# A change to a kernel

A Trainium2 kernel in raw Bass. Each change is traced through the code before it is run; then its result is given, and at the end why.

## The inputs

From the reference program:

~~~python
D_MODEL = 2048
BATCH = 1
SEQ = 256
DEPTH = 1
D_HGRN = D_MODEL // 2
HGRN_HEAD_DIM = 128
HGRN_HEADS = D_HGRN // HGRN_HEAD_DIM
D_CONV = D_MODEL - D_HGRN
D_MIX = D_HGRN + D_CONV
CONV_WIDTH = 3
CHUNK = 64
D_FF = -(-8 * D_MODEL // (3 * 256)) * 256
EPS = 1e-6
SPLIT_SIZES = (D_HGRN, D_HGRN, D_HGRN, D_HGRN, D_HGRN, D_CONV, D_CONV, D_CONV)
D_IN_PROJ = sum(SPLIT_SIZES)
SPLIT_OFFSETS = [int(o) for o in np.cumsum(SPLIT_SIZES)[:-1]]
N_HEADS_MLA = 8
Q_LORA_RANK = 512
KV_LORA_RANK = 512
QK_NOPE_DIM = 128
QK_ROPE_DIM = 64
QK_HEAD_DIM = QK_NOPE_DIM + QK_ROPE_DIM
V_HEAD_DIM = 128
MLA_WIDTH = N_HEADS_MLA * V_HEAD_DIM
N_HEADS_SB = 8
SB_HEAD_DIM = 128
SB_WIDTH = N_HEADS_SB * SB_HEAD_DIM
D_FF_2 = -(-8 * D_MODEL // (3 * 256)) * 256
D_IN = Q_LORA_RANK + KV_LORA_RANK + QK_ROPE_DIM + 3 * SB_WIDTH + 2 * D_MODEL
Q_BLOCK = 128
ROPE_THETA = 10000.0
_drawn_inputs = setup_inputs
def setup_inputs(seed=0):
    out = dict(first_inputs(seed))
    for name, value in second_inputs(seed + 1).items():
        if name != "x":
            out[name + "_2"] = value
    return out
def setup_inputs(seed=0):
    import zlib
    import numpy as np
    out = dict(_drawn_inputs(seed))
    spreads = {}
    factors = {'hgrn_norm_w': 6.934,
     'ffn_norm_w': 4.356,
     'final_norm_w': 2.677,
     'g_norm1_2': 7.138,
     'g_norm2_2': 4.209,
     'g_q_latent_2': 8.0,
     'g_kv_latent_2': 8.0,
     'g_q_head_2': 8.0,
     'g_k_head_2': 8.0}
    for name, (base, spread) in spreads.items():
        noise = np.random.default_rng([zlib.crc32(name.encode()), seed]).standard_normal(out[name].shape)
        drawn = base * np.exp(spread * noise) if base else spread * noise
        out[name] = __import__('jax').numpy.asarray(drawn.astype(out[name].dtype))
    for name, factor in factors.items():
        out[name] = (out[name] * factor).astype(out[name].dtype)
    return out
~~~

## The kernel

This version passes the check below. Parts that the changes do not touch are left out, as marked.

~~~python
from contextlib import ExitStack
from dataclasses import dataclass
import numpy as np
import concourse.bass as bass
from concourse import mybir
P = 128
S = 256
D = 2048
KT = D // P
EPS = 1e-6
BIG = -1.0e30
ALU = mybir.AluOpType
ACT = mybir.ActivationFunctionType
F32 = mybir.dt.float32
F32R = mybir.dt.float32r
I32 = mybir.dt.int32
AX_X = mybir.AxisListType.X
RAW = 4
HL = 4
AHEAD = HL - 1
NSTAT = 320
SKEW = 4
SPARE = 4
WARM = 14
LIFE = 14
KB = 1024
VEC_COLS = (
# ... lines 28 to 31 left out
VEC_AT = {}
NVEC = 0
# ... lines 34 to 36 left out
PARTS = ((0, 6), (6, 11))
ADA_BATCHES = (range(8), range(8, 16), range(16, 20), range(20, 24))
XT_AT = (0, 2, 4, 6, 8, 10, 12, 16)
# ... lines 40 to 51 left out
    def add(kind, arg, name, nb, groups, lhs, kts=None):
        kts = kts or [4 * g + i for g in groups for i in range(4)]
        blocks.append(Block(kind, arg, name, nb, tuple(groups), lhs, tuple(kts), len(blocks)))
    def ffn(f, w_gu, w_dn, lhs):
        for part, (f0, f1) in enumerate(PARTS):
            for j in range(f0, f1):
                add("fgate", (f, j), w_gu, j, range(4), lhs)
                add("fup", (f, j), w_gu, 11 + j, range(4), lhs)
            for j in range(4):
                add("fdown", (f, part, j), w_dn, j, range(f0, f1), "a", list(range(4 * (f1 - f0))))
    at = {"q": 0, "ff": 2, "fb": 4, "i": 6, "gate": 8, "b": 10, "c": 12, "h": 14}
    for g in range(2):
        for kind in ("q", "ff", "fb", "i", "gate", "c", "h", "b"):
# ... lines 65 to 95 left out
        self.at = {(b.kind,) + b.arg: b for b in self.blocks}
# ... lines 97 to 132 left out
    def start_of(self, *key):
        b = self.at[key]
        return next(c for c, ch in enumerate(self.chunks) if ch[0] is b and ch[1] == 0)
# ... lines 136 to 180 left out
    def end(self, *key):
        return self.last[self.at[key].index, 1] + 1
    def begin(self, *key):
        return self.first[self.at[key].index]
    def buffers(self):
        self.buf, self.after, ring = {}, {}, []
# ... lines 187 to 214 left out
    def unit_free(self, u):
        if u in self.ada_base:
            return self.ada_base[u] + 1
        return self.split_at[self.last_chunk[u]] + 1
class Dry:
    def __getattr__(self, name):
        def op(*args, **kwargs):
            return self
        return op
class Counts:
    def __init__(self, sem):
        self.sem, self.sems = sem, {}
        self.value, self.n = {}, {}
        self.bank, self.banks = {}, 0
        self.real = False
    def of(self, name):
        if name not in self.sems:
            self.sems[name] = self.sem("s_" + name)
        return self.sems[name]
    def ev(self, name, *key):
        self.n[name] = self.n.get(name, 0) + 1
        if not self.real:
            assert (name,) + key not in self.value, (name, key)
            self.value[(name,) + key] = self.n[name]
        return self.of(name), 1
    def on(self, name, *key):
        if not self.real:
            return self.of(name), 1
        return self.of(name), self.value[(name,) + key]
    def again(self):
        self.real, self.n, self.banks = True, {}, 0
def two_block_kernel(nc, a, out):
    ctx = ExitStack()
    with ctx:
        def sem(name):
            return ctx.enter_context(nc.semaphore(name))
        pl = Plan({n: v.shape[0] for n, v in a.items()})
        bk = Counts(sem)
        ev, on = bk.ev, bk.on
        top = [nc.sbuf_base + (-nc.sbuf_base) % 64]
        def nbytes(shape):
            return int(np.prod(shape[1:])) * 4
        def at(name, shape, dt, offset):
            assert offset + nbytes(shape) <= nc.sbuf_usable_end, (name, offset)
            return nc.alloc_sbuf_tensor_at(name, shape, dt, offset=offset)
        def take(n):
            o = top[0]
            top[0] += n + (-n) % 64
            return o
        def new(name, shape, dt=F32):
            return at(name, shape, dt, take(nbytes(shape)))
        raw = [new(f"raw{i}", [P, 4, 512]) for i in range(RAW)]
        whi = [new(f"whi{i}", [P, 2, 512], F32R) for i in range(HL)]
        wlo = [new(f"wlo{i}", [P, 2, 512], F32R) for i in range(HL)]
        x_at = take(16 * KB)
        x = at("x", [P, 2, D], F32, x_at)
        hH = new("hH", [P, KT, S], F32R)
        hL = new("hL", [P, KT, S], F32R)
        ident = new("ident", [P, P])
        ones_r = new("ones_r", [P, P], F32R)
        sel = new("sel", [P, P])
        vec = new("vec", [P, NVEC])
        grope = new("grope", [P, 2, 64])
        cosd = new("cosd", [P, 2, 64])
        sind = new("sind", [P, 2, 64])
        kpe = new("kpe", [P, 2, 64])
        stat = new("stat", [P, NSTAT])
        adaF = new("adaF", [P, 96])
        posi = new("posi", [P, 2], I32)
        freq = new("freq", [P, 32])
        T = [new(f"tmp{i}", [P, 512]) for i in range(7)]
        ada_at = take(4 * KB)
        AD = [at(f"adacc{i}", [P, 512], F32, ada_at + 2 * KB * i) for i in range(2)]
        arena = top[0]
        mix_at = top[0]
        mH = new("mH", [P, KT, S], F32R)
        mL = new("mL", [P, KT, S], F32R)
        xT = at("xT", [P, KT, S], F32, mix_at)
        Qx = at("Qx", [P, 2, 1024], F32, x_at)
        Kx = at("Kx", [P, 2, 1024], F32, x_at + 8 * KB)
        qT = new("qT", [P, 1024])
        TA = new("TA", [P, 2048])
        TB = new("TB", [P, 1024])
        ST = new("ST", [P, 2, 4, P])
        sx_at = top[0]
        SX = new("SX", [P, 2, 4, P])
        KC = at("KC", [P, 1024], F32, sx_at)
        Vv = new("Vv", [P, 2, 512])
        Gg = new("Gg", [P, 2, 512])
        U = new("U", [P, 4, S + 2])
        msk = new("msk", [P, 7, P], I32)
        top[0] = arena
        aH_at = top[0]
        aH = new("aH", [P, 24, S], F32R)
        aL_at = top[0]
        aL = new("aL", [P, 24, S], F32R)
        for i, kt in enumerate((20, 0, 4, 8)[:SPARE]):
            whi.append(at(f"xhi{i}", [P, 2, 512], F32R, aH_at + kt * KB))
            wlo.append(at(f"xlo{i}", [P, 2, 512], F32R, aL_at + kt * KB))
        fwB = new("fwB", [P, D])
        gtB = new("gtB", [P, D])
        gT = new("gT", [P, 32])
        grow = nc.dram_tensor("grow", (2, D), F32, kind="Internal").ap()
        AUX = [new("aux", [P, 512]), T[4]] + AD
        FT = new("turned", [P, 2, 512])
        across = nc.dram_tensor("across", (2, 2, P, 512), F32, kind="Internal").ap()
        top[0] = arena
        r1 = top[0]
        qn = new("qn", [P, 8, S])
        kn = new("kn", [P, 8, S])
        qr = new("qr", [P, 8, S])
        kr = new("kr", [P, 4, S])
        vm = new("vm", [P, 2, 1024])
        yaH = at("yaH", [P, 8, S], F32R, r1)
        yaL = at("yaL", [P, 8, S], F32R, r1 + 8 * KB)
        ybH = at("ybH", [P, 8, S], F32R, r1 + 16 * KB)
        ybL = at("ybL", [P, 8, S], F32R, r1 + 24 * KB)
        ya_at = top[0]
        ya = new("ya", [P, 8, S])
        r3 = top[0]
        qs = new("qs", [P, 8, S])
        ks = new("ks", [P, 8, S])
        vs = new("vs", [P, 2, 1024])
        amask = new("amask", [P, 2, 384])
        late_part = new("late_part", [P, P])
        NS = [at(f"square{m}", [P, 512], F32, ya_at + 2 * KB * m) for m in range(2)]
        gl_at = [r1 + 32 * KB, ya_at, ya_at + 4 * KB] + [r3 + 4 * KB * i for i in range(5)]
        gl = [at(f"gl{i}", [P, 2, 512], F32, o) for i, o in enumerate(gl_at)]
        cqH = at("cqH", [P, 4, S], F32R, r3)
        cqL = at("cqL", [P, 4, S], F32R, r3 + 4 * KB)
        ckH = at("ckH", [P, 4, S], F32R, r3 + 8 * KB)
        ckL = at("ckL", [P, 4, S], F32R, r3 + 12 * KB)
        banks = [ctx.enter_context(nc.psum_tensor(f"bank{i}", [P, 512], F32)) for i in range(8)]
        halves = {"h1": (hH, hL), "mix": (mH, mL), "h2": (hH, hL), "a": (aH, aL), "h3": (hH, hL),
                  "cq": (cqH, cqL), "ck": (ckH, ckL), "ya": (yaH, yaL), "yb": (ybH, ybL), "me": (hH, hL),
                  "h4": (hH, hL)}
        def visit(v):
            return sem_visit, v + 1
        def acc(b, m):
            return banks[2 * (b.index % 2) + m]
        def summed(b, m):
            return acc(b, m)[:, :].rearrange("p (a b) -> p b a", b=2)
        def plain(t):
            return t.rearrange("p (b a) -> p b a", b=2)
        def acc_free(b, m):
            return sem_acc[2 * (b.index % 2) + m], 1
        def acc_read(b, m):
            return sem_acc[2 * (b.index % 2) + m], pl.acc_n[b.index, m] + 1
        def next_bank(e, *key):
            n = bk.banks
            bk.banks += 1
            bk.bank[key] = n
            if n >= 4:
                e.wait_ge(sem_side[n % 4], n // 4)
            return banks[4 + n % 4]
        def side(*key):
            return banks[4 + bk.bank.get(key, 0) % 4]
        def side_free(*key):
            return sem_side[bk.bank.get(key, 0) % 4], 1
        def side_read(*key):
            n = bk.bank.get(key, 0) if not bk.real else bk.bank[key]
            return sem_side[n % 4], n // 4 + 1
        def raw_here(u):
            return sem_raw[u % RAW], 16 * (u // RAW + 1)
        sem_visit = bk.of("visit")
        sem_acc = [sem(f"s_acc{i}") for i in range(4)]
        sem_side = [sem(f"s_side{i}") for i in range(4)]
        sem_raw = [sem(f"s_raw{i}") for i in range(RAW)]
        sem_first = [sem(f"s_first{i}") for i in range(5)]
        sem_xT = [sem(f"s_xT{i}") for i in range(7)]
        sem_x1, sem_vec, sem_late, sem_pos = sem("s_x1"), sem("s_vec"), sem("s_late"), sem("s_pos")
        sem_row, sem_gt = sem("s_row"), sem("s_gt")
        sem_away, sem_back = sem("s_away"), sem("s_back")
        sem_ident, sem_fw, sem_am, sem_out = sem("s_ident"), sem("s_fw"), sem("s_am"), sem("s_out")
        def vc(name, i=0, n=1):
            return vec[:, VEC_AT[name] + i:VEC_AT[name] + i + n]
        stat_n = [0]
        def cols(n):
            b = stat_n[0]
            stat_n[0] += n
            assert stat_n[0] <= NSTAT
            return b
        def sc(b, n=1):
            return stat[:, b:b + n]
        b_half, b_warm = cols(16), cols(1)
        b_c, b_e, b_lb, b_om = cols(16), cols(16), cols(16), cols(16)
        b_quad, ssq, b_r1, b_r2 = cols(4), cols(8), cols(2), cols(2)
        b_o, b_s = [cols(8), cols(8)], [cols(8), cols(8)]
        b_ss, b_mm, b_r3, b_r34 = cols(16), cols(4), cols(2), cols(2)
        b_A1, b_A2, b_r5, b_pf = cols(16), cols(16), cols(2), cols(2)
        b_li, b_lr = [cols(2), cols(2)], [cols(2), cols(2)]
        b_kss, b_qss = cols(2), cols(16)
        b_nr = {"q": cols(16), "k": cols(16)}
        b_ni = {k: cols(8) for k in (("q", 0), ("q", 1), ("k", 0), ("k", 1))}
        b_mx = [cols(6) for _ in range(3)]
        b_rr = cols(2)
        def f(ap):
            return ap.bitcast(F32)
        def v4(t):
            return t[:, :].rearrange("p (a b) -> p a b", a=4)
        def v8(t):
            return t[:, :].rearrange("p (a b) -> p a b", a=8)
        def by_token(ap):
            return ap.rearrange("p k (i t) -> p i k t", t=32)
        def in_turn(m):
            return FT[:, m, :].rearrange("p (i k t) -> p i k t", i=4, k=4)
        def tok_half(t3, m):
            return t3.rearrange("p (a b) -> p a b", a=4)[:, :, P * m:P * m + P]
        def pair_ap(t, base, n, h):
            ap = t[:, :, :]
            return bass.AP(tensor=ap.tensor, offset=ap.offset + base,
                           ap=[list(ap.ap[0]), [2 * h, n // (2 * h)], [1024 + h, 2], [1, h]])
        def narrow(t, side_by_side, lo):
            if not side_by_side:
                return t.rearrange("p (k n) -> p k n", n=64)
            return t.rearrange("p a b -> p (a b)").rearrange("p (k h n) -> p k h n", h=2, n=64)[:, :, lo, :]
        SQ = T + AD[:1]
        def ev_tmp(b, m):
            return T[2 * (b.index % 2) + m]
        def ffn_tmp(j, m):
            return T[2 * (j % 2) + m]
        H0 = [pl.end("fb", g) + 6 for g in range(2)]
        SELECT = pl.begin("ff", 0) + 9
        ROPE0 = pl.begin("fgate", 1, 8) + 4
        QR0 = pl.end("uqr")
        MLA0 = pl.begin("heads", "qs", 0) + 6
        SPLIT0 = MLA0 + 3 * 7 + 8
        SB0 = pl.end("heads", "ks", 1) + 4
        GT0 = {2: pl.end("sb", 0) + 2, 5: pl.ada_done[23] + 2}
        SK = pl.skew
        SLOTS = len(pl.visits) + 4
        blocks = pl.blocks
        def live(s):
            for b in blocks:
                t = s - pl.last[b.index, 1] - 1
                if 0 <= t < LIFE:
                    yield b, t
        def late0(b):
            return 5 if b.index == 0 else 0
        ups = [b for b in blocks if b.kind == "fup" and b.arg[1] + 1 not in (PARTS[0][1], PARTS[1][1])]
        def sent(b):
            return sem_away, 32 * (ups.index(b) + 1)
        def landed(b):
            return sem_back, 64 * (ups.index(b) + 1)
        def hlev(u):
            lev = (u - 3) // 3 - 1
            return lev if u % 3 == 0 and -1 <= lev <= 6 else None
        EVT = ("q", "h", "b")
        def ada_part(js):
            i = ADA_BATCHES.index(js)
            whole = kpe[:, :, :].rearrange("p a b -> p (a b)") if i == 0 else late_part[:, :]
            return whole[:, 64 * (i == 3):64 * (i == 3) + 16 * len(js)]
        def tensor_program(e):
            def turn(o, i, n=P):
                return e.transpose(o, i, ident[0:n, 0:n])
            def turn_tokens(b, m, key):
                t, o = ev_tmp(b, m), next_bank(e, *key)
                for k in range(4):
                    ins = turn(o[:, P * k:P * k + P], t[:, P * k:P * k + P])
                ins.then_inc(*ev("pe_turn", *key))
            def turn_pair(src, k0, key):
                o = next_bank(e, *key)
                for i in range(2):
                    for m in range(2):
                        ins = turn(o[:, P * (2 * i + m):P * (2 * i + m) + P], src(m)[:, P * (k0 + i):P * (k0 + i) + P])
                ins.then_inc(*ev("pe_turn", *key))
            def block_side(b, t):
# ... lines 482 to 492 left out
                elif kind == "out" and t in (2, 3):
                    e.wait_ge(*on("dve_x1", b.index, 1))
                    turn_pair(lambda m: x[:, m, :], 4 * b.arg[0] + 2 * (t - 2), (b.index, t - 2))
                elif kind == "fup" and t == 2 and b not in ups:
                    f_, j = b.arg
                    for m in range(2):
                        e.wait_ge(*acc_read(b, m))
                        o = next_bank(e, b.index, m)
                        for k in range(4):
                            ins = turn(o[:, P * k:P * k + P], ffn_tmp(j, m)[:, P * k:P * k + P])
                        ins.then_inc(*ev("pe_turn", b.index, m))
                elif kind == "latent" and t == 4:
# ... lines 505 to 581 left out
            def mla_head(h, t):
                if t == 0:
                    if h == 0:
                        e.wait_ge(*side_read("rope", "k", 1))
                        e.wait_ge(*side_read("rope", "q", 1))
                    o = next_bank(e, "mla", h, "score")
                    for lo, hi, qa, ke in ((0, 128, 0, 128), (128, 384, 128, 256)):
                        e.matmul(o[:, lo:hi], qn[:, h, qa:qa + P], kn[:, h, 0:ke], start=True, stop=False)
                        ins = e.matmul(o[:, lo:hi], qr[:, h, qa:qa + P], kr[:, h // 2, 0:ke], start=False, stop=True)
                    ins.then_inc(*ev("pe_head", "mla", h, "score"))
                else:
                    values(h, vm, "mla", t, on("dve_head", "mla", h, "p"))
            def sb_head(h, t):
                if t == 0:
                    if h == 0:
                        e.wait_ge(*side_read(pl.at["heads", "ks", 1].index, 1))
                    o = next_bank(e, "sb", h, "score")
                    e.matmul(o[:, 0:P], qs[:, h, 0:P], ks[:, h, 0:P], start=True, stop=True)
                    e.matmul(o[:, P:384], qs[:, h, P:S], ks[:, h, :], start=True, stop=True).then_inc(
                        *ev("pe_head", "sb", h, "score"))
                else:
                    values(h, vs, "sb", t, on("dve_head", "sb", h, "p"))
# ... lines 604 to 641 left out
            def norm_first(w, m, p):
                y, c0 = T[2 * m + p // 2], S * (p % 2)
                if p < 2:
                    e.wait_ge(*on("dve_norm", w, m, "y0", p))
                elif p == 2:
                    e.wait_ge(*on("act_norm", w, m, "y1"))
                o = next_bank(e, "norm", w, m, p)
                turn(o[:, 0:P], y[:, c0:c0 + P])
                turn(o[:, P:S], y[:, c0 + P:c0 + S]).then_inc(*ev("pe_norm", w, m, p))
            def norm_rest(w, j, p):
                if p == 0:
                    e.wait_ge(*on("act_norm", w, j, "rest"))
                    e.wait_ge(*on("dve_norm", w, j, "rest"))
                o = next_bank(e, "norm", w, j, p)
                for i in range(2):
                    for m in range(2):
                        c0 = S * p + P * i
                        ins = turn(o[:, P * (2 * i + m):P * (2 * i + m) + P], T[2 * (j - 2) + m][:, c0:c0 + P])
                ins.then_inc(*ev("pe_norm", w, j, p))
            def amid(v):
                for w, v0 in enumerate(SK):
                    k = v - v0
                    if k == 7:
                        norm_first(w, 0, 2)
                        norm_first(w, 0, 3)
                    elif k in (11, 12):
                        norm_first(w, 1, 2 * (k - 11))
                        norm_first(w, 1, 2 * (k - 11) + 1)
                    elif 14 <= k <= 17:
                        norm_rest(w, 2 + (k - 14) // 2, (k - 14) % 2)
            def left_here(b, i, ci, m):
# ... lines 673 to 683 left out
                elif b.kind == "fdown" and b.arg[2] == 0 and i == 0 and kt % 4 == 0 and m == 0:
                    up = pl.at["fup", b.arg[0], PARTS[b.arg[1]][0] + kt // 4]
                    for m_ in range(2):
                        e.wait_ge(*(on("dve_aL", up.index, m_) if up in ups else side_read(up.index, m_)))
                elif (b.kind == "latent" and b.arg == (0,) or b.kind == "fgate" and b.arg == (2, 0)) and (
                        i == 0 or (kt, m) == (1, 1)):
# ... lines 690 to 705 left out
            def pairs(w, i):
                return w[:, i, :].rearrange("p (b a) -> p a b", b=2)
# ... lines 708 to 748 left out
        def scalar_program(e):
            def cast(c):
# ... lines 751 to 754 left out
                if c == 0:
                    for k in range(2):
                        e.wait_ge(sem_first[k], 16)
                        e.copy(whi[i][:, k:k + 1, :], raw[0][:, k:k + 1, :]).then_inc(*ev("act_hi", c, k))
                        feature(1 + k)
                    return
# ... lines 761 to 764 left out
                if b.kind == "kpe":
                    for k, w in enumerate((whi, wlo)):
                        e.copy(narrow(w[i][:, :, :], True, 0), narrow(raw[u % RAW][:, k, :], False, 0)).then_inc(
                            *ev("act_hi", c, k))
                    return
                e.copy(whi[i][:, :, :], raw[u % RAW][:, 2 * hf:2 * hf + 2, :]).then_inc(*ev("act_hi", c, 0))
            def feature(kt):
                if kt in XT_AT:
                    e.wait_ge(sem_xT[XT_AT.index(kt)], 16)
                e.activation(hH[:, kt, :], xT[:, kt, :], ACT.Copy, bias=0.0, scale=vc("attn_norm_w", kt)).then_inc(
                    *ev("act_h1", kt))
            def scaled_high(hi, key, k0, gname):
                o = side(*key)
                e.wait_ge(*on("pe_turn", *key))
                for i in range(2):
                    ins = e.activation(hi[:, k0 + i, :], o[:, S * i:S * i + S], ACT.Copy, bias=0.0, scale=vc(gname, k0 + i))
                ins.then_inc(*ev("act_half", *key))
            def block_side(b, t):
# ... lines 783 to 800 left out
                elif kind in ("q", "h") and t == 2:
                    for m in range(2):
                        e.wait_ge(*on("pe_turn", b.index, m))
                        d = tok_half(qT[:, :], m) if kind == "q" else U[:, :, 1 + P * m:1 + P * m + P]
                        e.copy(d, v4(side(b.index, m))).then_inc(*side_free(b.index, m))
                elif kind in ("ff", "fb") and t in (2, 3):
                    m, z = t - 2, int(kind == "ff")
# ... lines 808 to 812 left out
                elif kind == "b" and t == 3:
                    g = b.arg[0]
                    for m in range(2):
                        e.wait_ge(*side_read(b.index, m))
                        e.copy(mH[:, 8 + 4 * g:12 + 4 * g, P * m:P * m + P], v4(T[5 + m])).then_inc(
                            *ev("act_half", b.index, m))
                elif kind == "out" and t == 1:
                    j = b.arg[0]
                    for m in range(2):
                        e.wait_ge(*on("dve_x1", b.index, m))
                        e.activation(acc(b, m)[:, :], x[:, m, 512 * j:512 * j + 512], ACT.Square, bias=0.0, scale=1.0,
                                     accum_out=sc(ssq + 4 * m + j)).then_inc(*acc_free(b, m))
                elif kind == "out" and t in (2, 3):
                    scaled_high(hH, (b.index, t - 2), 4 * b.arg[0] + 2 * (t - 2), "ffn_norm_w")
                elif kind == "fgate" and t == 0:
                    f_, j = b.arg
                    e.wait_ge(*visit(end))
                    if b.arg == (1, 0):
                        e.wait_ge(*on("pool_pow", "r2"))
                    for m in range(2):
                        e.activation(plain(ffn_tmp(j, m)[:, :]), summed(b, m), ACT.Sigmoid, bias=0.0,
                                     scale=sc(b_r2 + m) if f_ == 1 else 1.0).then_inc(*ev("act_sig", b.index, m))
                elif kind == "fup" and t == 3 and b in ups:
                    for m in range(2):
                        e.wait_ge(*on("dve_turned", b.index, m))
                        for q in range(4):
                            for i in range(4):
                                ins = e.copy(FT[32 * q:32 * q + 32, m, P * i:P * i + P],
                                             ffn_tmp(b.arg[1], m)[32 * i:32 * i + 32, P * q:P * q + P])
                        ins.then_inc(*ev("act_moved", b.index, m))
                elif kind == "fup" and t == 11 and b in ups:
                    f_, j = b.arg
                    k0 = 4 * (j - PARTS[j >= 6][0])
                    for m in range(2):
                        e.wait_ge(*on("act_moved", b.index, m))
                        e.copy(by_token(aH[:, k0:k0 + 4, P * m:P * m + P]), in_turn(m)).then_inc(
                            *ev("act_half", b.index, m))
                elif kind == "fup" and t == 2 and b not in ups:
                    f_, j = b.arg
                    k0 = 4 * (j - PARTS[j >= 6][0])
                    for m in range(2):
                        e.wait_ge(*on("pe_turn", b.index, m))
                        e.copy(aH[:, k0:k0 + 4, P * m:P * m + P], v4(side(b.index, m))).then_inc(
                            *ev("act_half", b.index, m))
                elif kind == "fdown" and b.arg[:2] == (1, 1) and b.arg[2] < 3 and t == 1:
                    j = b.arg[2]
                    for m in range(2):
                        o = acc(b, m)[:, :]
                        e.wait_ge(*on("dve_fin", j, m, "s"))
                        e.activation(o, T[5 + m][:, :], ACT.Square, bias=0.0, scale=1.0, accum_out=sc(b_ss + 8 * m + j)).then_inc(
                            *ev("act_fin", j, m))
                        e.wait_ge(*on("dve_fin", j, m, "x"))
                        e.wait_ge(*on("act_fin", j, m))
                        e.activation(o, x[:, m, 512 * j:512 * j + 512], ACT.Square, bias=0.0, scale=1.0,
                                     accum_out=sc(b_ss + 8 * m + 4 + j)).then_inc(*acc_free(b, m))
                elif kind == "latent" and t == 0:
                    e.wait_ge(*visit(end))
                    for m in range(2):
                        e.copy(plain(ev_tmp(b, m)[:, :]), summed(b, m)).then_inc(*ev("act_evac", b.index, m))
                    for m in range(2):
                        e.wait_ge(*on("act_evac", b.index, m))
# ... lines 874 to 884 left out
                elif kind == "kpe" and t == 0:
                    e.wait_ge(*visit(end))
                    e.copy(ev_tmp(b, 0)[:, 0:S], acc(b, 0)[:, 0:S]).then_inc(*acc_free(b, 0))
                elif kind == "kpe" and t == 2:
                    e.wait_ge(*side_read(b.index))
# ... lines 890 to 893 left out
                elif kind in ("vs", "uv") and t == 0:
                    e.wait_ge(*visit(end))
                    d, n = (vs if kind == "vs" else vm), b.arg[0]
                    for m in range(2):
                        e.copy(plain(d[:, m, 512 * n:512 * n + 512]), summed(b, m)).then_inc(*acc_free(b, m))
                elif kind == "uqr" and t == 0:
                    e.wait_ge(*visit(end))
                    for m in range(2):
                        e.copy(plain(AD[m][:, :]), summed(b, m)).then_inc(*acc_free(b, m))
                elif kind == "uqr" and t == 1:
                    for m in range(2):
# ... lines 905 to 907 left out
                elif kind == "nope" and t == 0:
                    e.wait_ge(*visit(end))
                    for m in range(2):
                        e.copy(plain(ev_tmp(b, m)[:, :]), summed(b, m)).then_inc(*acc_free(b, m))
                elif kind == "nope" and t == 1:
                    for m in range(2):
# ... lines 914 to 926 left out
                elif kind == "heads" and t == 0:
                    e.wait_ge(*visit(end))
                    for m in range(2):
                        e.copy(plain(ev_tmp(b, m)[:, :]), summed(b, m)).then_inc(*acc_free(b, m))
                elif kind == "heads" and t == 2:
                    d, n = (qs if b.arg[0] == "qs" else ks), b.arg[1]
                    for m in range(2):
                        e.wait_ge(*on("pe_turn", b.index, m))
                        e.copy(d[:, 4 * n:4 * n + 4, P * m:P * m + P], v4(side(b.index, m))).then_inc(
                            *side_free(b.index, m))
                elif kind == "gl" and t == (3 if b.arg[0] == 3 else 0):
# ... lines 938 to 946 left out
                elif kind == "sb" and t in (2, 3):
                    m, j = t - 2, b.arg[0]
                    e.wait_ge(*on("pe_turn", b.index, m))
                    e.copy(hH[:, 4 * j:4 * j + 4, P * m:P * m + P], v4(side(b.index, m))).then_inc(
                        *ev("act_half", b.index, m))
                elif kind == "out2" and b.arg[0] < 3 and t == 1:
# ... lines 953 to 957 left out
            def hgrn(g, u):
                lev = hlev(u)
                if lev == -1:
                    for m in range(2):
                        e.wait_ge(*on("pe_hgrn", g, -1, m))
                        e.copy(ST[:, m, :, :], v4(side("lev", g, -1, m))).then_inc(*side_free("lev", g, -1, m))
                elif u == 4:
                    e.copy(KC[:, :], pair_ap(Kx, 0, 1024, 1)).then_inc(*ev("act_kc", g, 0))
                elif hlev(u - 1) is not None and hlev(u - 1) < 6:
                    lev = hlev(u - 1)
                    e.wait_ge(*on("pe_hgrn", g, lev, 1))
                    e.wait_ge(*on("dve_hgrn", g, lev, "u4"))
                    e.copy(KC[:, :], pair_ap(Kx, 0, 1024, 2 << lev)).then_inc(*ev("act_kc", g, lev + 1))
                elif u in (27, 28):
                    z = u - 27
                    e.wait_ge(*on("pe_sx", g, z))
                    e.copy(SX[:, z, :, :], v4(side("sx", g, z))).then_inc(*side_free("sx", g, z))
                elif u in (29, 30):
                    m = u - 29
# ... lines 977 to 981 left out
            def mla_head(h, t):
                s, k = T[4 + h % 3], b_mx[h % 3]
                if t == 1:
                    e.wait_ge(*on("dve_head", "mla", h, "max"))
                    e.activation(s[:, 0:P], s[:, 0:P], ACT.Exp, bias=sc(k), scale=1.0, accum_out=sc(k + 2))
                    e.activation(s[:, P:384], s[:, P:384], ACT.Exp, bias=sc(k + 1), scale=1.0,
                                 accum_out=sc(k + 3)).then_inc(*ev("act_head", "mla", h, "exp"))
                elif t == 6:
                    e.wait_ge(*on("pe_head", "mla", h, "y"))
                    e.copy(ya[:, h, :], side("mla", h, "y")[:, 0:S]).then_inc(*side_free("mla", h, "y"))
            def sb_head(h, t):
                s, l = T[4 + h % 3][:, 0:384], T[h % 2][:, 0:384]
                if t == 1:
                    e.wait_ge(*side_read("sb", h, "score"))
                    e.activation(l, s, ACT.Sigmoid, bias=0.0, scale=-1.0).then_inc(*ev("act_head", "sb", h, "l"))
                    e.activation(s, s, ACT.Sigmoid, bias=0.0, scale=1.0).then_inc(*ev("act_head", "sb", h, "beta"))
                elif t == 6:
                    e.wait_ge(*on("pe_head", "sb", h, "y"))
                    e.copy(ybH[:, h, :], side("sb", h, "y")[:, 0:S]).then_inc(*ev("act_half", "sb", h))
            def turned_weights(key, h):
                e.wait_ge(*on("pe_head", key, h, "turn"))
                e.copy(T[4 + h % 3][:, 0:384], side(key, h, "turn")[:, 0:384]).then_inc(*side_free(key, h, "turn"))
            def side_work(s):
                for b, t in live(s):
# ... lines 1006 to 1024 left out
                for which, base in (("q", QR0 + 11), ("k", QR0 + 23)):
                    if s in (base, base + 1):
# ... lines 1027 to 1029 left out
                        if which == "q":
# ... lines 1031 to 1033 left out
                            e.copy(d[0:64, :, 0, :], o[0:64])
                            e.copy(d[64:128, :, 1, :], o[64:128]).then_inc(*side_free("rope", which, m))
                        else:
                            e.copy(kr[:, :, sl], o).then_inc(*side_free("rope", which, m))
                for h in range(8):
                    for key, base, head in (("mla", MLA0, mla_head), ("sb", SB0, sb_head)):
# ... lines 1040 to 1044 left out
                if 0 <= s - SPLIT0 < 4:
                    i = s - SPLIT0
                    if i == 0:
                        e.wait_ge(*on("pe_head", "mla", 7, "y"))
                        e.wait_ge(*side_read("mla", 7, "y"))
                    e.copy(yaH[:, 2 * i:2 * i + 2, :], ya[:, 2 * i:2 * i + 2, :]).then_inc(*ev("act_half", "ya", i))
                for w, v0 in enumerate(SK):
                    boundary(w, s - v0)
# ... lines 1053 to 1079 left out
                def y1(m):
                    e.wait_ge(*on("pool_pow", "norm", w, m))
                    e.activation(T[2 * m + 1][:, :], x[:, m, 512:1024], ACT.Copy, bias=0.0, scale=sc(b_r + m)).then_inc(
                        *ev("act_norm", w, m, "y1"))
                def shifted(key, aux, k0, n, second=False):
                    o = side("norm", w, *key)
                    e.wait_ge(*on("pe_norm", w, *key))
                    for i in range(int(second), 2):
                        sl = slice(n * i, n * i + n)
                        ins = e.activation(aux[:, sl], o[:, sl], ACT.Identity, bias=adaF[:, sh + k0 + i:sh + k0 + i + 1],
                                           scale=sc(b_A + k0 + i))
                    ins.then_inc(*side_free("norm", w, *key))
                def rest_y(j):
                    if j == 3:
                        e.wait_ge(*on("pe_norm", w, 1, 3))
                    e.activation(T[2 * (j - 2)][:, :], x[:, 0, 512 * j:512 * j + 512], ACT.Copy, bias=0.0,
                                 scale=sc(b_r)).then_inc(*ev("act_norm", w, j, "rest"))
# ... lines 1097 to 1139 left out
        def vector_program(e):
# ... lines 1141 to 1160 left out
            def feature(kt):
                e.wait_ge(*on("act_h1", kt))
                e.scalar_tensor_tensor(hL[:, kt, :], xT[:, kt, :], vc("attn_norm_w", kt), f(hH[:, kt, :]), ALU.mult,
                                       ALU.subtract).then_inc(*ev("dve_h1", kt))
            def scaled_low(hi, lo, key, k0, gname):
                o = side(*key)
                e.wait_ge(*on("act_half", *key))
                for i in range(2):
                    ins = e.scalar_tensor_tensor(lo[:, k0 + i, :], o[:, S * i:S * i + S], vc(gname, k0 + i),
                                                 f(hi[:, k0 + i, :]), ALU.mult, ALU.subtract)
                ins.then_inc(*side_free(*key))
            def mean(key, o, n, div):
                e.tensor_scalar(sc(o, n), sc(o, n), 1.0 / div, EPS, ALU.mult, ALU.add).then_inc(*ev("dve_mean", *key))
# ... lines 1174 to 1199 left out
                def add(o, i, name):
                    e.tensor_tensor(o, o, i, ALU.add).then_inc(*ev("dve_x0", name))
# ... lines 1202 to 1225 left out
            def block_side(b, t):
# ... lines 1227 to 1301 left out
                elif kind == "fgate" and t == 0:
# ... lines 1303 to 1307 left out
                    for m in range(2):
                        d, o = plain(ffn_tmp(j, m)[:, :]), summed(b, m)
                        e.wait_ge(*on("act_sig", b.index, m))
                        if f_ == 1:
                            e.scalar_tensor_tensor(d, o, sc(b_rr + m), d, ALU.mult, ALU.mult).then_inc(*acc_free(b, m))
                        else:
                            e.tensor_tensor(d, o, d, ALU.mult).then_inc(*acc_free(b, m))
                elif kind == "fup" and t == 0:
                    f_, j = b.arg
                    e.wait_ge(*visit(end))
                    for m in range(2):
                        e.wait_ge(*acc_read(pl.at["fgate", f_, j], m))
                        if b not in ups:
                            d = plain(ffn_tmp(j, m)[:, :])
                            e.tensor_tensor(d, summed(b, m), d, ALU.mult).then_inc(*acc_free(b, m))
                            continue
                        if ups.index(b):
                            e.wait_ge(*on("dve_aL", ups[ups.index(b) - 1].index, m))
                        for i in range(2):
                            s = ffn_tmp(j, m)[:, S * i:S * i + S].rearrange("p (k q c) -> p k q c", k=2, q=4)
                            d = FT[:, m, :].rearrange("p (q k c) -> p k q c", q=4, k=4)[:, 2 * i:2 * i + 2, :, :]
                            o = acc(b, m)[:, :].rearrange("p (k q c i) -> p i k q c", k=2, q=4, i=2)[:, i, :, :, :]
                            ins = e.tensor_tensor(d, o, s, ALU.mult)
                        ins.then_inc(*acc_free(b, m))
                elif kind == "fup" and t == 1 and b in ups:
                    for m in range(2):
                        e.wait_ge(*acc_read(b, m))
                        e.transpose(ffn_tmp(b.arg[1], m)[:, :], FT[:, m, :]).then_inc(*ev("dve_turned", b.index, m))
                elif kind == "fup" and t == 12 and b in ups:
                    f_, j = b.arg
                    k0 = 4 * (j - PARTS[j >= 6][0])
                    for m in range(2):
                        hi, lo = (by_token(w[:, k0:k0 + 4, P * m:P * m + P]) for w in (aH, aL))
                        e.wait_ge(*on("act_half", b.index, m))
                        e.tensor_tensor(lo, in_turn(m), f(hi), ALU.subtract).then_inc(*ev("dve_aL", b.index, m))
                elif kind == "fup" and t == 3 and b not in ups:
                    f_, j = b.arg
                    k0 = 4 * (j - PARTS[j >= 6][0])
                    for m in range(2):
                        sl = slice(P * m, P * m + P)
                        e.wait_ge(*on("act_half", b.index, m))
                        e.tensor_tensor(aL[:, k0:k0 + 4, sl], v4(side(b.index, m)), f(aH[:, k0:k0 + 4, sl]),
                                        ALU.subtract).then_inc(*side_free(b.index, m))
                elif kind == "fdown" and b.arg[:2] == (1, 0) and t == 0:
                    j = b.arg[2]
                    e.wait_ge(*visit(end))
                    for m in range(2):
                        d = x[:, m, 512 * j:512 * j + 512]
                        e.tensor_tensor(plain(d), plain(d), summed(b, m), ALU.add).then_inc(*acc_free(b, m))
                elif kind == "fdown" and b.arg[:2] == (1, 1) and b.arg[2] < 3 and t == 0:
# ... lines 1358 to 1434 left out
                elif kind == "mla" and t == 0:
                    j = b.arg[0]
                    e.wait_ge(*visit(end))
                    for m in range(2):
                        if m == 0:
                            e.wait_ge(*acc_read(pl.at["gl", j], 1))
                        e.tensor_tensor(plain(ffn_tmp(j, m)[:, :]), summed(b, m), plain(gl[j][:, m, :]), ALU.mult).then_inc(
                            *acc_free(b, m))
                elif kind == "sb" and t == 0:
# ... lines 1444 to 1465 left out
            def final_norm(b, m):
                j = b.arg[2]
                d, s, sl = x[:, m, 512 * j:512 * j + 512], T[5 + m][:, :], slice(512 * j, 512 * j + 512)
                e.tensor_tensor(plain(s), plain(d), summed(b, m), ALU.add).then_inc(*ev("dve_fin", j, m, "s"))
                e.wait_ge(*on("dve_fin", j, m, "s"))
                e.tensor_tensor(d, s, fwB[:, sl], ALU.mult).then_inc(*ev("dve_fin", j, m, "x"))
# ... lines 1472 to 1485 left out
            def rotate(o, src, aux, m, heads, key):
                def part(ap, i):
                    return ap[:, :, 32 * i:32 * i + 32]
                if key == ("k", 0):
                    e.wait_ge(*on("dve_rope", "tables"))
                for i in range(2):
                    sn = sind[:, m, 32 * i:32 * i + 32].unsqueeze(1).to_broadcast([P, heads, 32])
                    e.tensor_tensor(part(aux, i), part(src, 1 - i), sn, ALU.mult)
                e.tensor_tensor(o, src, cosd[:, m, :].unsqueeze(1).to_broadcast([P, heads, 64]), ALU.mult).then_inc(
                    *ev("dve_rope", key, "cos"))
                e.wait_ge(*on("dve_rope", key, "cos"))
                e.tensor_tensor(o, o, aux, ALU.add).then_inc(*ev("dve_rope", key, "done"))
            def rope_tables(k):
                A, K = T[5][:, 0:P], T[6][:, 0:P]
# ... lines 1500 to 1586 left out
            def carry(g, lev, t4, z, half, tz, name):
                h, n2, cur = 1 << lev, 512 >> lev, (TA, TB)[lev % 2]
                tv = cur[:, 0:2048 >> lev].rearrange("p (z n two) -> p z n two", z=2, two=2)
                o = t4[:, z, :].rearrange("p (n two i) -> p n two i", two=2, i=h)[:, :, half, :]
                d = tv[:, tz, :, 1 - half].unsqueeze(2).to_broadcast([P, n2, h])
                if lev:
                    e.wait_ge(*on("dve_hgrn", g, lev - 1, name))
                elif t4 is Qx:
                    e.wait_ge(*on("dve_hgrn", g, "q", z))
                e.tensor_tensor(o, o, d, ALU.mult).then_inc(*ev("dve_hgrn", g, lev, name))
            def pick(g, lev, m):
                e.wait_ge(*on("pe_hgrn", g, lev, m))
                if lev == 0:
                    e.wait_ge(*side_read("lev", g, -1, m))
                    e.wait_ge(sem_late, 32)
                mk = msk[:, lev, :].unsqueeze(1).to_broadcast([P, 4, P])
                e.copy_predicated(ST[:, m, :, :], mk, v4(side("lev", g, lev, m))).then_inc(*side_free("lev", g, lev, m))
# ... lines 1604 to 1641 left out
            def gate_row(part):
                e.wait_ge(*on("dve_ada", 8 if part == 2 else 20, "done"))
                e.transpose(gT[:, :], adaF[:, 32 * (part // 2):32 * (part // 2) + 32]).then_inc(*ev("dve_gt", part))
# ... lines 1645 to 1690 left out
                def add(m):
                    e.wait_ge(*visit(pl.last[b.index, m]))
                    if w == 0:
                        final_norm(b, m)
                    else:
                        gated_add(b, 2, 3, m)
# ... lines 1697 to 1712 left out
                def y0(m):
                    e.wait_ge(*on("pool_pow", "norm", w, m))
                    for i in range(2):
                        sl = slice(S * i, S * i + S)
                        e.tensor_scalar(T[2 * m][:, sl], x[:, m, sl], sc(b_r + m), None, ALU.mult).then_inc(
                            *ev("dve_norm", w, m, "y0", i))
                def halved(key, aux, k0, tl, n):
                    z = aux[:, 0:2 * n].rearrange("p (a b) -> p a b", a=2)
                    hi, lo = hH[:, k0:k0 + 2, tl], hL[:, k0:k0 + 2, tl]
                    e.wait_ge(*side_read("norm", w, *key))
                    e.tensor_copy(hi, z).then_inc(*ev("dve_norm", w, *key, "hi"))
                    e.wait_ge(*on("dve_norm", w, *key, "hi"))
                    e.tensor_tensor(lo, z, f(hi), ALU.subtract).then_inc(*ev("dve_norm", w, *key, "lo"))
                def piece(m, p):
                    halved((m, p), AUX[p], 2 * p, slice(P * m, P * m + P), P)
                def rest_y(j):
                    if j == 3:
                        e.wait_ge(*on("pe_norm", w, 1, 3))
                    e.tensor_scalar(T[2 * (j - 2) + 1][:, :], x[:, 1, 512 * j:512 * j + 512], sc(b_r + 1), None,
                                    ALU.mult).then_inc(*ev("dve_norm", w, j, "rest"))
# ... lines 1733 to 1834 left out
            def power(o, i, n, *key):
                e.wait_ge(*on("dve_mean", *key))
                e.tensor_tensor(sc(o, n), sc(i, n), sc(b_half, n), ALU.pow).then_inc(*ev("pool_pow", *key))
# ... lines 1838 to 1857 left out
            def load_xT(i):
                sl = slice(XT_AT[i], XT_AT[i + 1])
                e.dma_start(xT[:, sl, :], a["xT"][:, sl, :]).then_inc(sem_xT[i], 16)
# ... lines 1861 to 1892 left out
            def after(s):
                return next(u for u in range(RAW, len(pl.units)) if pl.unit_free(u - RAW) >= s)
# ... lines 1895 to 1933 left out
            def _(e):
                tensor_program(e)
            @block.scalar
            def _(e):
                scalar_program(e)
            @block.vector
            def _(e):
                vector_program(e)
            @block.gpsimd
            def _(e):
                gpsimd_program(e)
            @block.sync
            def _(e):
                sync_program(e)
NBLOCKS = {"w_in": 16, "w_out": 4, "w_gu": 22, "w_down": 4, "w_ada": 24, "w_in2a": 2, "w_in2b": 14, "w_kpe": 1,
           "w_uq": 3, "w_ukv": 4, "w_mla": 4, "w_sb": 4, "w_out2": 4, "w_gu2": 22, "w_down2": 4}
def kernel(**inputs):
    import concourse.bacc as _bacc
    from concourse.bass_utils import run_bass_kernel_spmd as _run
    arrays = layout(inputs)
    nc = _bacc.Bacc("TRN2", target_bir_lowering=False, num_devices=1)
    out = declare(nc, arrays)
    two_block_kernel(nc, *out)
    r = _run(nc, [{f"in_{n}_dram": v for n, v in arrays.items()}], core_ids=[0])
    return r.results[0]["out_0_dram"]
def declare(nc, arrays):
    a = {}
    for name, v in arrays.items():
        a[name] = nc.dram_tensor(f"in_{name}_dram", v.shape, mybir.dt.from_np(v.dtype), kind="ExternalInput").ap()
    a["x"] = a["x"].rearrange("(m p) d -> p m d", p=P)
    o = nc.dram_tensor("out_0_dram", (1, S, D), F32, kind="ExternalOutput").ap()
    return a, o.rearrange("o (m p) d -> p (o m) d", p=P)
def layout(inputs):
    i = {k: np.asarray(v) for k, v in inputs.items()}
    def units(w):
        k, n = w.shape
        u = w.reshape(k // 512, 4, P, n // 512, 512).transpose(3, 0, 2, 1, 4)
        return np.ascontiguousarray(u).reshape(-1, P, 2048)
    def feat(v):
        return np.ascontiguousarray(v.reshape(-1, P).T)
# ... lines 1974 to 2020 left out
~~~

## The check

Each version is built for the chip and then run in the instruction-level simulator with its race detector on. The run must end, and the outputs must be finite and agree with the reference within bounds. A version can fail by a data race, a semaphore race, a deadlock, NaN or inf, wrong values, a read of memory that it has not written, or a refusal by the build. The simulator fills memory that was never written with NaN and refuses most reads of bytes that still belong to an earlier tile.

## Change 1, to the kernel above

~~~diff
--- before.py
+++ after.py
@@ -282,7 +282,9 @@
         adaF = new("adaF", [P, 96])
         posi = new("posi", [P, 2], I32)
         freq = new("freq", [P, 32])
+        t_at = top[0]
         T = [new(f"tmp{i}", [P, 512]) for i in range(7)]
+        T2 = [at(f"two{i}", [P, 2, 512], F32, t_at + 4 * KB * i) for i in range(2)]
         ada_at = take(4 * KB)
         AD = [at(f"adacc{i}", [P, 512], F32, ada_at + 2 * KB * i) for i in range(2)]
         arena = top[0]
@@ -317,7 +319,6 @@
         grow = nc.dram_tensor("grow", (2, D), F32, kind="Internal").ap()
         AUX = [new("aux", [P, 512]), T[4]] + AD
         FT = new("turned", [P, 2, 512])
-        across = nc.dram_tensor("across", (2, 2, P, 512), F32, kind="Internal").ap()
         top[0] = arena
         r1 = top[0]
         qn = new("qn", [P, 8, S])
@@ -384,7 +385,6 @@
         sem_xT = [sem(f"s_xT{i}") for i in range(7)]
         sem_x1, sem_vec, sem_late, sem_pos = sem("s_x1"), sem("s_vec"), sem("s_late"), sem("s_pos")
         sem_row, sem_gt = sem("s_row"), sem("s_gt")
-        sem_away, sem_back = sem("s_away"), sem("s_back")
         sem_ident, sem_fw, sem_am, sem_out = sem("s_ident"), sem("s_fw"), sem("s_am"), sem("s_out")
         def vc(name, i=0, n=1):
             return vec[:, VEC_AT[name] + i:VEC_AT[name] + i + n]
@@ -452,10 +452,9 @@
         def late0(b):
             return 5 if b.index == 0 else 0
         ups = [b for b in blocks if b.kind == "fup" and b.arg[1] + 1 not in (PARTS[0][1], PARTS[1][1])]
-        def sent(b):
-            return sem_away, 32 * (ups.index(b) + 1)
-        def landed(b):
-            return sem_back, 64 * (ups.index(b) + 1)
+        MOVES = tuple((q, i) for q in range(4) for i in range(4))
+        def moved(b, q, i):
+            return FT[32 * q:32 * q + 32, :, P * i:P * i + P], T2[b.arg[1] % 2][32 * i:32 * i + 32, :, P * q:P * q + P]
         def hlev(u):
             lev = (u - 3) // 3 - 1
             return lev if u % 3 == 0 and -1 <= lev <= 6 else None
@@ -832,19 +831,19 @@
                     for m in range(2):
                         e.activation(plain(ffn_tmp(j, m)[:, :]), summed(b, m), ACT.Sigmoid, bias=0.0,
                                      scale=sc(b_r2 + m) if f_ == 1 else 1.0).then_inc(*ev("act_sig", b.index, m))
-                elif kind == "fup" and t == 3 and b in ups:
-                    for m in range(2):
-                        e.wait_ge(*on("dve_turned", b.index, m))
-                        for q in range(4):
-                            for i in range(4):
-                                ins = e.copy(FT[32 * q:32 * q + 32, m, P * i:P * i + P],
-                                             ffn_tmp(b.arg[1], m)[32 * i:32 * i + 32, P * q:P * q + P])
-                        ins.then_inc(*ev("act_moved", b.index, m))
-                elif kind == "fup" and t == 11 and b in ups:
+                elif kind == "fup" and 2 <= t < 8 and b in ups:
+                    if t == 2:
+                        for m in range(2):
+                            e.wait_ge(*on("dve_turned", b.index, m))
+                    for q, i in MOVES[3 * t - 6:3 * t - 3]:
+                        ins = e.copy(*moved(b, q, i))
+                    if t == 7:
+                        ins.then_inc(*ev("act_moved", b.index))
+                elif kind == "fup" and t == 8 and b in ups:
                     f_, j = b.arg
                     k0 = 4 * (j - PARTS[j >= 6][0])
-                    for m in range(2):
-                        e.wait_ge(*on("act_moved", b.index, m))
+                    e.wait_ge(*on("act_moved", b.index))
+                    for m in range(2):
                         e.copy(by_token(aH[:, k0:k0 + 4, P * m:P * m + P]), in_turn(m)).then_inc(
                             *ev("act_half", b.index, m))
                 elif kind == "fup" and t == 2 and b not in ups:
@@ -1333,7 +1332,7 @@
                     for m in range(2):
                         e.wait_ge(*acc_read(b, m))
                         e.transpose(ffn_tmp(b.arg[1], m)[:, :], FT[:, m, :]).then_inc(*ev("dve_turned", b.index, m))
-                elif kind == "fup" and t == 12 and b in ups:
+                elif kind == "fup" and t == 9 and b in ups:
                     f_, j = b.arg
                     k0 = 4 * (j - PARTS[j >= 6][0])
                     for m in range(2):
~~~

### Trace

1. Hunks in order.
- Hunk 1: `t_at` marks the base of `T`. New tensors `T2[0..1]`, shape [128, 2, 512] fp32, lie at `t_at + 4 KB * i` over `T[0..3]`.
- Hunks 2 and 3: the DRAM tensor `across` and the semaphores `sem_away`, `sem_back` go.
- Hunk 4: `sent` and `landed` go. `MOVES` (16 pairs) and `moved` arrive, with destination `FT` and source `T2[j % 2]`, both m in one copy.
- Hunk 5, ScalarE: 32 copies at t=3 become 16 copies over t=2..7. `act_moved` fires once, at t=7. The `aH` copy moves from t=11 to t=8.
- Hunk 6, VectorE: the `aL` subtraction moves from t=12 to t=9.

2. Do the aliases cover the right bytes? Each `T[i]` takes 512 × 4 = 2048 bytes, a multiple of 64, so `T[i]` sits at `t_at + 2048 i`. `T2[0]` covers bytes 0..4095, which are `T[0]` and `T[1]`. `T2[1]` covers 4096..8191, which are `T[2]` and `T[3]`. `ffn_tmp(j, m)` is `T[2 * (j % 2) + m]`, so `T2[j % 2][:, m, :]` holds the same bytes. `at` does not move `top`, so no space is added.

3. Who writes those bytes under the name `two0` or `two1`? No instruction does. The writer is `e.transpose(ffn_tmp(b.arg[1], m)[:, :], FT[:, m, :])`, under `tmp0..3`, and it writes all 128 partitions and 512 columns at the same address. The bytes are therefore written before the read, which waits on `dve_turned`. `two0` is allocated over the bytes of `tmp0..1`, and the check refuses most reads of bytes that still belong to an earlier tile. Whether that refusal tracks names in a raw kernel with fixed offsets, the Trainium skill does not say. One printed case reads across names: `Qx` and `Kx` lie over `x`, and `xT` lies over `mH`, but their writers are partly left out. This stays an open risk rather than a shown fault.

4. Does any removed name remain in use? No printed line calls `sent`, `landed` or `across`. The passing code already did the moves on ScalarE, and the diff does not touch `sync_program`, which is partly left out.

5. Do the slices cover all 16 moves? t=2 gives [0:3], t=3 [3:6], t=4 [6:9], t=5 [9:12], t=6 [12:15], and t=7 gives [15:18], which is the single move (3, 3). The total is 15 + 1 = 16, and `ins` is bound at t=7. Each source [32, 2, 128] matches its destination [32, 2, 128]. Partitions come from dim 0 and start at 0, 32, 64 or 96. The m step of 512 elements stays inside the 1024-element row, as the Trainium skill's page "SBUF — State Buffer" requires of later dims. The data mapping equals the old one for each m.

6. Order inside one block. The moves write `FT`, which the transposes read. At t=2 ScalarE waits on `dve_turned` for m=0 and m=1, so both reads of `FT` and both writes of `ffn_tmp` are complete before the first move. The 16 destinations are disjoint, with distinct partitions q or columns i. At t=8 `e.wait_ge(*on("act_moved", b.index))` precedes the read `in_turn(m)`. The increment rides on the last move only, which is the form the old code used per m, and ScalarE's queue is strict FIFO. VectorE reads `FT` at t=9 after `act_half`, which follows that wait. Events match: `act_moved` has key `(b.index,)` on both sides.

7. Spacing of blocks. `fgate` and `fup` each have 16 k-tiles, and they alternate. The visit count per block comes from left-out lines, but it can be bounded. At t=0 the next `ups` block waits on `dve_aL` of the previous one, which VectorE issued at t=12 in the passing code. That issue must precede the wait in VectorE's own stream, so up-to-up spacing is at least 12 slots. With two equal blocks, each block spans L ≥ 6. The offsets in `amid` (k up to 17 after a skew start) and `LIFE = 14` fit L = 8, which is 8 chunks of 2 k-tiles.

8. Who next writes `FT`? The next `ups` block writes it at t=0, after `on("dve_aL", previous, m)`. For each m, `dve_aL` follows `act_half(m)`, which follows `act_moved`. Issuing at t=9 instead of t=12 places it earlier in the stream, so the wait is met sooner and no new cycle forms. The non-`ups` blocks j=5 and j=10 do not touch `FT`.

9. Who next writes the source bytes? The last read of `T2[j % 2]` now comes at t=7 instead of t=3. Gate j+1 uses the other parity. Gate j+2 writes the same bytes by the ScalarE sigmoid at its t=0, which is 3L slots after up j's t=0, at least 18. The t=8 wait on `act_moved` stands earlier in the same ScalarE stream, so the reads are complete. VectorE's multiply there waits on `act_sig`. Across the part boundary, up 4 is followed by gate 5, up 5 (`T[2..3]`) and four `fdown` blocks before gate 6 writes `T[0..1]`. The printed `fdown` code uses `T[5..6]`. After up 9, gate 10 writes `T[0..1]` while the moves read `T[2..3]`. `rope_tables` uses `T[5]` and `T[6]` in its printed line, and the rest is left out.

10. Does the earlier `aH`/`aL` write collide with anything? The write moves 3 slots earlier. For part 1, j=6 writes k-tiles 0..3, last read by part 0's `fdown` matmuls. Those ended before gate 6 and up 6 ran, and ScalarE's `visit(end)` wait at gate 6's t=0 covers them. The spare weight buffers `xhi`/`xlo` alias `aH`/`aL` at k-tiles 20, 0, 4, 8. K-tile 20 belongs to j=5, which is outside `ups` and unchanged. K-tiles 0, 4, 8 belong to j=0, 1, 2 and j=6, 7, 8. When the plan hands out those spares is decided in lines that are left out. ScalarE's latest printed visit wait before t=8 is the next gate's t=0 if L ≤ 8, the same wait that preceded t=11, so the printed ordering against TensorE is no weaker for that L. Earlier arena users (`mH`, `qT`, `TA`) finish before gate 0.

11. Can TensorE be starved into a cycle? `left_here` waits on `dve_aL` for `fdown`, and that event now comes earlier. ScalarE's wait on `dve_turned` moves from t=3 to t=2, and VectorE issues the transposes at t=1, a slot before. The transposes need only `acc_read(b, m)` from VectorE's own t=0. That in turn needs `visit(end)`, whose weight casts ScalarE issued in earlier slots. If VectorE's stream holds a `low` split ahead of t=1 that waits on a ScalarE cast issued after the t=2 wait, a cycle would form. That order sits in left-out loops. The printed pairs elsewhere use the same one-slot gap between engines, for example `act_half` at t=8 and its wait at t=9. Neighbouring ScalarE casts write `whi` and do not touch `FT` or `T`.

12. Weighing. No printed line shows a certain fault. The riskiest new access is the read of `T2[j % 2]`, under a name that nothing writes. Its bytes are written by the VectorE transpose and ordered by `e.wait_ge(*on("dve_turned", b.index, m))` at t=2. The possible faults rank as follows: a refused read through the alias first, then a race with a spare weight buffer, then a deadlock from the earlier wait. The version is expected to pass.

Verdict before the run: it passes the check (chance of passing: 73 in 100).

### Result

The version read memory that it had not written, or went out of bounds.

~~~text
RuntimeError: Attempt to read data for sbuf tensor two0_83 (id: 40) accessed memory that's potentially conflicting with
  - tmp0_76 (line 259, 
~~~

## Trying a fix

Step 3 named this refusal and step 12 ranked it first: `two0_83` (id 40) is the reader through `T2`, while `tmp0_76`, with the cut line number 259, holds the conflicting bytes. Writers and moves need one tensor, so `T[0..3]` must become views of `T2`.

~~~diff
--- before.py
+++ after.py
@@ -283,7 +283,6 @@
         posi = new("posi", [P, 2], I32)
         freq = new("freq", [P, 32])
-        t_at = top[0]
-        T = [new(f"tmp{i}", [P, 512]) for i in range(7)]
-        T2 = [at(f"two{i}", [P, 2, 512], F32, t_at + 4 * KB * i) for i in range(2)]
+        T2 = [new(f"two{i}", [P, 2, 512]) for i in range(2)]
+        T = [T2[i // 2][:, i % 2, :] for i in range(4)] + [new(f"tmp{i}", [P, 512]) for i in range(4, 7)]
         ada_at = take(4 * KB)
         AD = [at(f"adacc{i}", [P, 512], F32, ada_at + 2 * KB * i) for i in range(2)]
~~~

Every access to `T[0..3]` now goes through `two0` or `two1`, so the moves read the tensor that the transposes write. The total stays 2 × 4096 + 3 × 2048 = 14336 bytes, at the same addresses. Views are sliced again, as printed code does with `late_part[:, :]`. A left-out use that needs a tensor handle, or a hidden race around the earlier `aH` and `aL` writes, is the remaining risk. A pass is likelier. Chance of passing: 77 in 100.

The patched version passed the check.

The run confirms that the refusal is gone and no second fault showed in it; the patched version was not run on a chip. The patch only quiets the check: the same instructions touch the same addresses in the same order. It gives up nothing. "the cut line number 259" misreads a whole number. "must become views" is too strong: copies per m from `ffn_tmp`, as before, would also do.

## Why change 1 failed

The rule comes from the check and the message: the simulator refuses most reads of bytes that still belong to an earlier tile, and it tracks ownership per tensor. Before the change the moves read `ffn_tmp(b.arg[1], m)`, the name that the transpose writes.

By the code only the checker objects: addresses coincide and the wait on `dve_turned` orders the read after the write (not run on a chip).

The trace in hindsight. Step 3 reached the place: "Who writes those bytes under the name `two0` or `two1`? No instruction does." It then closed with "This stays an open risk rather than a shown fault", and step 12 opened with the false "No printed line shows a certain fault". Both leaned on the `dve_turned` wait, which settles order, not ownership. The assumption was that the refusal might ignore tensor names in a raw kernel, although the check states the refusal without such an exception.

The printed code gave no counterexample. `Qx` is written under its own name in `carry` (in place; the first writers of `Qx` and `Kx` are left out), `xT` by `load_xT`, and `mH` by the `kind == "b"` copy, so those aliases did not show a read under a never-written name. Step 3's "One printed case reads across names" is therefore not borne out by the printed lines. With `T2` appearing only as the source in `moved`, the printed lines already decided the refusal.

Step 11 cited "`act_half` at t=8 and its wait at t=9" as precedent, but the change itself introduced that pair; the passing pair was t=11 to t=12, also one slot apart. Step 10's "if L ≤ 8" likely overreached at L = 8: `live` yields blocks in order, so the t=8 copy of the earlier block would come ahead of the next gate's t=0 visit wait in the same slot. The race and deadlock suspicions apply equally to the patched version and did not fire there.

To carry over. When a change adds a tensor with `at` over the bytes of an existing one, find, for each read under the new name, an earlier write of those bytes under that name. Where the bytes still belong to the old tensor instead, the simulator refuses most such reads however well semaphores order them.
